# A change to a kernel

A Trainium2 kernel in raw Bass. Each change is traced through the code before it is run; then its result is given, and at the end why.

## The inputs

From the reference program:

~~~python
D_MODEL = 1024
BATCH = 1
SEQ = 256
DEPTH = 2
CHUNK = 64
HEAD_DIM = 64
D_POOL = D_MODEL // 4
POOL_WINDOWS = (2, 4, 8, 16)
N_POOL_GROUPS = len(POOL_WINDOWS)
POOL_GROUP = D_POOL // N_POOL_GROUPS
D_CHUNK = 3 * D_MODEL // 8
N_CHUNK_HEADS = D_CHUNK // HEAD_DIM
LEFT_CHUNKS = 8
BAND = (LEFT_CHUNKS + 1) * CHUNK
REL_CLIP = 128
D_SB = D_MODEL - D_POOL - D_CHUNK
N_SB_HEADS = D_SB // HEAD_DIM
SB_BLOCK = 128
D_IN = D_POOL + 3 * D_CHUNK + 3 * D_SB
D_FF = ((8 * D_MODEL // 3 + 127) // 128) * 128
N_EXPERTS = 8
TOP_K = 2
D_FF_EXPERT = D_FF
N_DENSE = (DEPTH + 1) // 2
N_MOE = DEPTH // 2
ALPHA = (2.0 * DEPTH) ** 0.25
BETA = (8.0 * DEPTH) ** -0.25
LN_EPS = 1e-5
RMS_EPS = 1e-6
NEG_INF = -1e30
GRID_W = 64
BLOCK = 128
NA_HEADS = 8
NA_ROW_K = 8
NA_COL_K = 16
SW_Q_HEADS = 8
SW_KV_HEADS = 2
SW_WINDOW = 128
DIFF_HEADS = 4
N_BRANCH = 3
BRANCH_W = 512
D_FF_2 = 2816
ROPE_THETA = 10000.0
EPS = 1e-6
NEG = -1e30
A_W = NA_HEADS * HEAD_DIM
B_QW = SW_Q_HEADS * HEAD_DIM
def setup_inputs(seed=0):
    out = dict(first_inputs(seed))
    for name, value in second_inputs(seed + 1).items():
        if name != "x":
            out[name + "_2"] = value
    return out
def setup_inputs(seed=0):
    import zlib
    import numpy as np
    out = dict(_drawn_inputs(seed))
    spreads = {}
    factors = {'pool_scale': 3.155, 'sw_sink_2': 8.0, 'diff_lambda_k1_2': 4.998, 'ffn2_post_g_2': 2.706}
    for name, (base, spread) in spreads.items():
        noise = np.random.default_rng([zlib.crc32(name.encode()), seed]).standard_normal(out[name].shape)
        drawn = base * np.exp(spread * noise) if base else spread * noise
        out[name] = __import__('jax').numpy.asarray(drawn.astype(out[name].dtype))
    for name, factor in factors.items():
        out[name] = (out[name] * factor).astype(out[name].dtype)
    return out
~~~

## The kernel

This version passes the check below. Parts that the changes do not touch are left out, as marked.

~~~python
import math
from contextlib import ExitStack
import numpy as np
import concourse.bass as bass
from concourse import mybir
# ... lines 6 to 11 stand in the diff
AX_X = mybir.AxisListType.X
P = 128
D = 1024
S = 256
TT = S // P
KD = D // P
HD = 64
N_LAYERS = 2
FF = 2816
FCH = 256
N_FCH = FF // FCH
N_EXPERTS = 8
# ... lines 24 to 42 left out
MIX = (("in", "qk0", 512, 0), ("in", "va", 512, 1024), ("in", "qk1", 512, 512), ("in", "kb", 256, 1536),
# ... lines 44 to 66 left out
def shape_constants():
    q = np.arange(S)[:, None]
    k = np.arange(S)[None, :]
    chunk_mask = np.where(k // 64 <= q // 64, 0.0, NEG)[:, ::-1]
    sb_mask = np.where(k < q, 0.0, NEG)
    sw_mask = np.where(np.abs(q - k) <= 128, 0.0, NEG)
    c0 = np.clip(q % GRID_W - 8, 0, GRID_W - 16)
    na_mask = np.where((k % GRID_W >= c0) & (k % GRID_W < c0 + 16), 0.0, NEG)[:, ::-1]
    masks = np.stack([chunk_mask, sb_mask, na_mask, sw_mask]).astype(np.float32)
    pos = np.arange(S, dtype=np.float32)
    inv = np.float32(10000.0) ** (-np.arange(0, HD, 2, dtype=np.float32) / np.float32(HD))
    ang = (pos[:, None] * inv[None, :]).astype(np.float32)
    ang = np.concatenate([ang, ang], axis=1)
    sign = np.concatenate([-np.ones(32), np.ones(32)])[None, :]
    rope = np.stack([np.cos(ang), np.sin(ang) * sign]).astype(np.float32)
    pool = np.zeros((S, 4, S), np.float64)
    for g, w in enumerate(POOL_WINDOWS):
        for t in range(S):
            lo = max(0, t - w + 1)
# ... lines 86 to 93 stand in the diff
        self.half, self.rest = half, rest
    def at(self, base):
# ... lines 96 to 100 left out
class Expert:
    def __init__(self, index, odd):
        self.index, self.odd = index, odd
# ... lines 104 to 106 left out
def program(nc, a, out):
    with ExitStack() as ctx:
        def sb(name, shape, dt=F32):
            return ctx.enter_context(nc.sbuf_tensor(name, shape, dt))
        def sem(name):
            return ctx.enter_context(nc.semaphore(name))
        with nc.sbuf_tensor("x_hi", [P, TT, D], F32R) as x_hi, \
                nc.sbuf_tensor("kept", [P, 2 * FCH], F32) as _, \
# ... lines 115 to 120 stand in the diff
        raw_a = sb("raw_a", [P, 2, 4096])
        hi_a = sb("hi_a", [P, 2, 4096], F32R)
        lo_a = sb("lo_a", [P, 2, 4096], F32R)
        with nc.sbuf_tensor("mixb", [P, TT, 3072], F32) as mixb:
            pass
        with nc.sbuf_tensor("lo_b", [P, 2, 2048], F32R) as lo_b:
            pass
        raw_b = sb("raw_b", [P, 2, 2048])
        hi_b = sb("hi_b", [P, 2048], F32R)
        x = sb("x", [P, TT, D])
        uT_hi = sb("uT_hi", [P, KD, S], F32R)
        uT_lo = sb("uT_lo", [P, KD, S], F32R)
        hT_hi = sb("hT_hi", [P, 4, S], F32R)
        hT_lo = sb("hT_lo", [P, 4, S], F32R)
        merged = sb("merged", [P, TT, D])
        vec = sb("vec", [P, 2, D])
        qkT = sb("qkT", [P, 2, 512])
        with nc.sbuf_tensor("raw_c", [P, 2048], F32) as raw_c:
            pass
        sc = sb("sc", [P, 2, TT, S])
        pT = sb("pT", [P, 2, TT, S])
        bias = sb("bias", [P, 2, TT, S])
        mask = sb("mask", [P, TT, S])
        ident = sb("ident", [P, P])
        rope = sb("rope", [P, 2, TT, HD])
        pre_g = sb("pre_g", [P, 3 * N_LAYERS * KD])
        stat = sb("stat", [P, 256])
        earlier = sb("earlier", [P, 64])
        rt = sb("rt", [P, 64])
        rt_parts = sb("rt_parts", [P, KD, 2, N_EXPERTS], F32R)
# ... lines 151 to 155 left out
        ss = stat[:, 0:8]
        rstd = stat[:, 8:16]
        sm = stat[:, 16:18]
        smb = stat[:, 204:206]
        ssb = stat[:, 200:202]
        nmean = stat[:, 148:152]
        pre_rstd = stat[:, 152:154]
        pre_q = stat[:, 154:156]
        half_pow = stat[:, 20:28]
        negmax = stat[:, 32:40].rearrange("p (s t) -> p s t", t=TT)
        psums = stat[:, 40:48].rearrange("p (s t) -> p s t", t=TT)
        esink = stat[:, 48:56].rearrange("p (s t) -> p s t", t=TT)
        rsum = stat[:, 56:64].rearrange("p (s t) -> p s t", t=TT)
        logit = stat[:, 64:80].rearrange("p (t e) -> p t e", t=TT)
        top = stat[:, 80:82]
        rank = stat[:, 208:224].rearrange("p (t e) -> p t e", t=TT)
        gates = stat[:, 104:120].rearrange("p (t e) -> p t e", t=TT)
        gsum = stat[:, 120:122]
        lam_s = stat[:, 124:126]
        lam_e = stat[:, 126:128]
        nlam = stat[:, 128:129]
        nsink = stat[:, 136:144]
        zcol = stat[:, 144:145]
        chosen = stat[:, 160:176].rearrange("p (t e) -> p t e", t=TT)
# ... lines 180 to 188 stand in the diff
        sums = rows[0:64, :, 0:512]
        def places(which):
            return tp[:, which // 2, 8 * which:8 * which + 8]
        def pick(odd):
            return (hT_hi, hT_lo)[odd][:, 2, :]
        def put(odd):
            return (hT_hi, hT_lo)[odd][:, 3, :]
        acc = ctx.enter_context(nc.psum_tensor("acc", [P, 4, 512], F32))
        pp = ctx.enter_context(nc.psum_tensor("pp", [P, TT, 512], F32))
        tp = ctx.enter_context(nc.psum_tensor("tp", [P, 2, 512], F32))
# ... lines 199 to 204 stand in the diff
        s_early = sem("s_early")
        s_earlylo = sem("s_earlylo")
# ... lines 207 to 235 left out
        s_dve = sem("s_dve")
# ... lines 237 to 271 left out
        s_slots = sem("s_slots")
# ... lines 273 to 275 left out
        s_xhi = sem("s_xhi")
# ... lines 277 to 281 left out
        s_gath = sem("s_gath")
# ... lines 283 to 361 left out
        def is_last(e):
            return isinstance(e.index, int) and e.index == N_EXPERTS - 1
# ... lines 364 to 369 left out
        def _(sp):
            n = Tally()
            sp.dma_start(ident[:, :], a["c_ident"]).then_inc(s_xin[0], 16)
# ... lines 373 to 473 left out
        def _(pe):
# ... lines 475 to 481 left out
            def group(srcs, value, bank=None):
                if bank is None:
                    bank = n["g"] % 2
                    n["g"] += 1
                if bank_free[bank] is not None:
                    pe.wait_ge(*bank_free[bank])
# ... lines 488 to 566 left out
            def project_out(width, chunks):
                pe.wait_ge(s_accfree, n["acc"]) if n["acc"] else None
                for j in range(chunks):
                    slot = take_a()
                    wh = hi_a[:, slot, 0:KD * width].rearrange("p (k n) -> p k n", k=KD)
                    wl = lo_a[:, slot, 0:KD * width].rearrange("p (k n) -> p k n", k=KD)
                    for tt in range(TT):
                        wait_tile(tt)
                        for h in range(width // 512):
                            cs = slice(h * 512, (h + 1) * 512)
                            ks, ts = list(range(KD)), slice(tt * P, (tt + 1) * P)
                            if tt == 1 and j + 1 == chunks:
                                products(acc[:, tt * 2 + j + h, :], ks[:6], ts, lambda k: wh[:, k, cs],
# ... lines 580 to 582 left out
                            mm = products(acc[:, tt * 2 + j + h, :], ks, ts, lambda k: wh[:, k, cs],
                                          lambda k: wl[:, k, cs])
# ... lines 585 to 596 stand in the diff
                        for part, src in enumerate((x_hi, x_lo)):
                            mm = nc.tensor.matmul(acc[:, bank + k // 4, (k % 4) * P:(k % 4 + 1) * P],
# ... lines 599 to 605 stand in the diff
                lhs = put(odd)[:, tt * P:(tt + 1) * P]
                for h in halves:
                    cs = slice(512 * h, 512 * (h + 1))
                    for part, src in enumerate((y_hi, y_lo)):
                        mm = nc.tensor.matmul(acc[:, bank + h, :], lhs, src[:, cs], start=(part == 0),
                                              stop=(part == 1), skip_group_check=True)
                return mm
            def ffn(experts, sparse=False, ahead=False):
                a0, b0, g0, lo0, ppv0 = n["a"], n["b"], n["g"], n["lo"], n["ppv"]
                tiles = 1 if sparse else TT
                def gate_up(c, e, j):
                    slot = (a0 + c.rest) % 2
                    pe.wait_ge(s_alo, c.at(a0 + 1))
                    opening = experts == 1 and isinstance(j, int) and j == 1
                    if c.rest == 0:
                        wait_pp()
                    else:
                        pe.wait_ge(s_ppv, c.half * 4 + (2 * c.rest - opening + ppv0))
                    if sparse and isinstance(j, int) and j == 0:
# ... lines 625 to 627 left out
                        else:
                            pe.wait_ge(s_glo, e.index + 1)
                    wh = hi_a[:, slot, :].rearrange("p (g k n) -> p g k n", g=2, k=KD)
                    wl = lo_a[:, slot, :].rearrange("p (g k n) -> p g k n", g=2, k=KD)
                    for tt in range(tiles):
                        if opening and tt == 1:
# ... lines 634 to 636 left out
                        mm = products(pp[:, tt, :], range(KD), slice(tile * P, (tile + 1) * P),
                                      lambda k: wh[:, :, k, :], lambda k: wl[:, :, k, :])
                        mm.then_inc(s_pp, TT // tiles)
                def turn(c):
                    bank = (g0 + c.rest) % 2
# ... lines 642 to 652 left out
                def part(c, kk, tt, e, j, halves=(0, 1)):
# ... lines 654 to 656 left out
                    bank = 2 * e.odd if sparse else 2 * tt
                    hb = hi_c if slot and not sparse or is_last_rows(e, j) and sparse else hi_b
                    k, ts = (slot, slice(kk * P, (kk + 1) * P)) if sparse else (2 * slot + kk,
                                                                                slice(tt * P, (tt + 1) * P))
                    for h in halves:
                        cs = slice(kk * 1024 + h * 512, kk * 1024 + (h + 1) * 512)
                        mm = split3(acc[:, bank + h, :], hT_hi[:, k, ts], hT_lo[:, k, ts], hb[:, cs],
# ... lines 664 to 671 left out
                def head():
                    gate_up(Chunk(0, 0), Expert(0, 0), 0)
                    if experts > 1:
                        turn(Chunk(0, 0))
                def side_b(c, e, j):
# ... lines 677 to 685 left out
                    if sparse and is_last(e) and isinstance(j, int) and j == N_FCH - 2:
# ... lines 687 to 693 left out
                    if not sparse or not isinstance(j, int):
                        return
# ... lines 696 to 707 stand in the diff
                        enter(c)
                        for h in range(2):
# ... lines 710 to 742 left out
            def attend(kind, src, between, behind, item):
# ... lines 744 to 759 left out
                def qk(m):
                    M = m0 + m
# ... lines 762 to 836 left out
            def mixer():
# ... lines 838 to 840 left out
                def units(count):
                    for _ in range(count):
                        m, u = n["unit"] // 4, n["unit"] % 4
                        what, which, width, _ = MIX[m]
# ... lines 845 to 848 left out
                        ts = slice(tt * P, (tt + 1) * P)
                        if what == "out":
                            bank, ks, cs = half, range(4), slice(512 * half, 512 * half + 512)
                            pe.wait_ge(s_tlo, turned[tt])
                        else:
                            bank, ks, cs = tt, range(4 * half, 4 * half + 4), slice(0, width)
                            wait_tile(tt)
                        if (what == "out" or half == 0) and fill_free[bank] is not None:
                            pe.wait_ge(*fill_free[bank])
# ... lines 858 to 915 left out
                pe.wait_ge(s_rope, n["rope"])
# ... lines 917 to 920 left out
                pe.wait_ge(s_rope, n["rope"])
# ... lines 922 to 933 left out
            def first_mixer(i):
# ... lines 935 to 937 left out
                def halves(count):
                    for _ in range(count):
# ... lines 940 to 953 left out
                        ts = slice(tt * P, (tt + 1) * P)
# ... lines 955 to 960 left out
                def out_piece():
# ... lines 962 to 969 left out
                    ts, cs = slice(tt * P, (tt + 1) * P), slice(512 * h, 512 * h + 512)
# ... lines 971 to 976 left out
                def out_rest():
# ... lines 978 to 980 left out
                    for tt in range(TT):
                        pe.wait_ge(s_tlo, turned[tt, 4])
                        ts = slice(tt * P, (tt + 1) * P)
# ... lines 984 to 1065 left out
            def router():
                wait_pp()
                pe.wait_ge(s_rlo, 1)
                for tt in range(TT):
                    ts = slice(tt * P, (tt + 1) * P)
                    if tt == 1:
                        second_tile()
                    for g in range(2):
                        pe.wait_ge(s_thi, n["uT"] - 3 + 2 * tt + g)
                        for k in range(4 * g, 4 * g + 4):
                            nc.tensor.matmul(pp[:, tt, 0:2 * N_EXPERTS], uT_hi[:, k, ts],
                                             rt_parts[:, k, :, :].rearrange("p c e -> p (c e)"), start=(k == 0),
                                             stop=False, skip_group_check=True)
                    for g in range(2):
                        pe.wait_ge(s_tlo, n["uT"] - 3 + 2 * tt + g)
                        for k in range(4 * g, 4 * g + 4):
                            mm = nc.tensor.matmul(pp[:, tt, 0:N_EXPERTS], uT_lo[:, k, ts], rt_parts[:, k, 0, :],
                                                  start=False, stop=(k == KD - 1), skip_group_check=True)
                    mm.then_inc(s_pp, 1)
# ... lines 1085 to 1091 stand in the diff
                nc.tensor.matmul(places(1), before_op, chosen[:, 1, :], start=False, stop=True)
                nc.tensor.matmul(places(2), any_op, chosen[:, 0, :], start=True, stop=False)
                nc.tensor.matmul(places(2), any_op, chosen[:, 1, :], start=False, stop=True) \
# ... lines 1095 to 1097 left out
            def turn_back():
                pe.wait_ge(s_glo, 1)
                for g in range(4):
# ... lines 1101 to 1103 left out
                    for kk in range(4):
                        mm = nc.tensor.transpose(tp[:, g % 2, kk * P:(kk + 1) * P],
                                                 x[:, tt, (k0 + kk) * P:(k0 + kk + 1) * P], ident[:, :])
                    mm.then_inc(s_back, 1)
                pe.wait_ge(s_backlo, 4)
# ... lines 1109 to 1115 stand in the diff
                start = Tally(n)
                with pe.If(full < 1):
                    ffn(N_EXPERTS, sparse=True)
                end = Tally(n)
# ... lines 1120 to 1125 stand in the diff
                n.update(end)
            pe.wait_ge(s_xin[0], 32)
            pe.sem_inc(s_bused, 2)
            for i in range(N_LAYERS):
                transpose_rows(x, at=6 if i else 4)
                first_mixer(i)
                transpose_rows(x, at=KD if i else 6, idle=20 if i else 4)
# ... lines 1133 to 1147 left out
        def _(act):
# ... lines 1149 to 1197 left out
            def gathered(odd, count):
                act.wait_ge(s_gath, count)
# ... lines 1200 to 1203 left out
            def gathered_opening():
                for h in range(2):
                    act.wait_ge((s_gathfront, s_gath)[h], 1)
# ... lines 1207 to 1216 left out
            def ffn(experts, final=False, sparse=False, scaled=False):
# ... lines 1218 to 1236 left out
                def hi_hidden(c):
# ... lines 1238 to 1240 left out
                    nc.scalar.activation(hT_hi[:, ks, :].rearrange("p k s -> p (k s)"),
                                         tp[:, (g0 + c.rest) % 2, 0:tiles * S], ACT.Copy).then_inc(s_thi, 1)
# ... lines 1243 to 1328 left out
            def soft_exp(m, kind):
                M = n["m0"] + m
# ... lines 1331 to 1334 left out
                for tt in range(TT):
                    src = acc[:, M % 2, tt * S:(tt + 1) * S] if kind == "diff" else sc[:, M % 2, tt, :]
                    last = nc.scalar.activation(sc[:, M % 2, tt, :], src, ACT.Exp,
                                                bias=negmax[:, M % 4, tt:tt + 1],
                                                accum_out=psums[:, M % 4, tt:tt + 1])
                if kind == "sw":
                    h = m // 2 + 4 * (m % 2)
                    last = nc.scalar.activation(esink[:, M % 4, :], negmax[:, M % 4, :], ACT.Exp,
                                                bias=sink[:, h:h + 1])
                last.then_inc(s_exp, 1)
            def sb_sigmoids(m):
                M = n["m0"] + m
# ... lines 1347 to 1407 left out
            def mixer(l):
# ... lines 1409 to 1415 left out
                def units(count):
                    for _ in range(count):
                        what, which, width, _ = MIX[n["unit"] // 4]
# ... lines 1419 to 1457 left out
                for tt in range(TT):
                    hi_turned(tt)
                    act.sem_inc(s_mixed, 1)
# ... lines 1461 to 1528 left out
            def norm_squares(tt):
                wait_nmean()
                squares([(x[:, tt, :], 6 + tt, nmean[:, tt:tt + 1], D ** -0.5)])
            def row_squares(tt):
                n["x"] += 1
                act.wait_ge(s_x, n["x"])
                squares([(x[:, tt, :], 2 + tt, 0.0, D ** -0.5)])
            def out_squares(tt, factor):
# ... lines 1537 to 1543 stand in the diff
            nc.scalar.activation(hi_a[:, 0, 0:2048], raw_a[:, 0, 0:2048], ACT.Copy).then_inc(s_ahalf, 1)
            landed[0] += 32
            n["a"] += 1
# ... lines 1547 to 1549 left out
            for i in range(N_LAYERS):
                if i == 0:
                    hi_halves()
                    act.wait_ge(s_rt, 16)
                    nc.scalar.activation(rt_parts[:, :, 0, :], rt[:, :].rearrange("p (k e) -> p k e", k=KD), ACT.Copy) \
# ... lines 1555 to 1558 left out
                for tt in range(TT):
                    norm_squares(tt)
                    if i == 1 and tt == 1:
                        nc.scalar.activation(x_hi[:, 0, :], x[:, 0, :], ACT.Copy).then_inc(s_xhi, 1)
                    hi_tile(tt)
                n["acc"] -= 1
                if i == 1:
                    nc.scalar.activation(x_hi[:, 1, :], x[:, 1, :], ACT.Copy).then_inc(s_xhi, 1)
                out_chunk(True)
                n["acc"] += 1
                if i == 1:
# ... lines 1570 to 1576 left out
                    with act.If(full < 1):
                        ffn(N_EXPERTS, sparse=True)
# ... lines 1579 to 1633 left out
        def _(dve):
            n = Tally()
            def link(ins):
                n["dve"] += 1
                ins.then_inc(s_dve, 1)
                dve.wait_ge(s_dve, n["dve"])
            def signal(s):
                dve.sem_inc(s, 1)
# ... lines 1642 to 1656 left out
            def lo_tile(tt, gained=False):
                for g in range(2):
# ... lines 1659 to 1662 left out
                    ks, ts = slice(4 * g, 4 * g + 4), slice(tt * P, (tt + 1) * P)
                    src = pT[:, g, :, :].rearrange("p k s -> p (k s)") if gained else tp[:, (n["g"] - 1) % 2, :]
                    nc.vector.tensor_tensor(uT_lo[:, ks, ts], src.rearrange("p (k s) -> p k s", k=4),
                                            uT_hi[:, ks, ts].bitcast(F32), ALU.subtract).then_inc(s_tlo, 1)
            def lo_turned(tt):
# ... lines 1668 to 1670 left out
                ts = slice(tt * P, (tt + 1) * P)
                nc.vector.tensor_tensor(hT_lo[:, :, ts], tp[:, 0, :].rearrange("p (k s) -> p k s", k=4),
                                        hT_hi[:, :, ts].bitcast(F32), ALU.subtract).then_inc(s_tlo, 1)
# ... lines 1674 to 1695 left out
            def write_pick(e, count):
                for tt in range(TT):
# ... lines 1698 to 1703 stand in the diff
                nc.vector.tensor_tensor(uT_lo[:, :, odd * P:(odd + 1) * P].rearrange("p (b k) s -> p b k s", b=2),
                                        acc[:, 2 * odd:2 * odd + 2, :].rearrange("p b (k s) -> p b k s", s=P), us,
# ... lines 1706 to 1714 left out
            def split_y(odd, count):
                dve.wait_ge(s_yhi, count)
# ... lines 1717 to 1719 left out
            def split_y_half(odd, count, h):
                dve.wait_ge(s_yhi, count)
# ... lines 1722 to 1724 left out
            def merge(tt, bank, e):
                dve.wait_ge(s_merged, e * 2 + 1)
                o = merged[:, tt, :].rearrange("p (h c) -> p h c", h=2)
                nc.vector.scalar_tensor_tensor(out=o, in0=acc[:, bank:bank + 2, :],
                                               scalar=gates[:, tt, bass.ds(e, 1)], in1=o, op0=ALU.mult,
                                               op1=ALU.add).then_inc(s_merged, 1)
            def ffn(experts, final=False, sparse=False, scaled=False):
# ... lines 1732 to 1780 left out
                def head():
                    if scaled:
                        wait_pre()
                    body(Chunk(0, 0), Expert(0, 0), None)
                def merge_before(tt, e):
                    dve.wait_ge(s_scat, e.index * 2 + (tt - 1))
                    merge(tt, 2 * (1 - e.odd), e.index - 1)
                def body(c, e, j):
# ... lines 1789 to 1809 left out
                    if not (sparse and is_last(e) and isinstance(j, int) and j == N_FCH - 2):
                        lo_next(c, 1)
                    if sparse and isinstance(j, int):
                        if j == 0:
# ... lines 1814 to 1819 stand in the diff
                            dve.wait_ge(s_merged, 2 * experts - 1)
                            nc.vector.scalar_tensor_tensor(out=x[:, :, :], in0=x[:, :, :], scalar=ALPHA,
                                                           in1=merged[:, :, :], op0=ALU.mult, op1=ALU.add) \
# ... lines 1823 to 1840 left out
            def norm_sum(tt, sparse=False, factor=ALPHA):
                bank = 2 - 2 * tt if sparse else 2 * tt
                for h in range(2):
                    dve.wait_ge((s_accfront, s_acc)[h][tt], n["acc"])
                    o, y = x[:, tt, 512 * h:512 * h + 512], acc[:, bank + h, :]
                    total = (sm, smb)[h][:, tt:tt + 1]
                    if sparse:
                        ins = nc.vector.scalar_tensor_tensor(out=o, in0=y, scalar=gates[:, tt, N_EXPERTS - 1:N_EXPERTS],
                                                             in1=o, op0=ALU.mult, op1=ALU.add, accum_out=total)
                    else:
                        ins = nc.vector.scalar_tensor_tensor(out=o, in0=o, scalar=factor, in1=y, op0=ALU.mult,
                                                             op1=ALU.add, accum_out=total)
                link(ins)
                nc.vector.tensor_scalar(nmean[:, tt:tt + 1], sm[:, tt:tt + 1], smb[:, tt:tt + 1], -1.0 / D * D ** -0.5,
                                        ALU.add, ALU.mult).then_inc(s_nmean, 1)
                link(nc.vector.tensor_scalar(nmean[:, 2 + tt:3 + tt], sm[:, tt:tt + 1], smb[:, tt:tt + 1], -1.0 / D,
# ... lines 1857 to 1924 left out
            def attend(kind, dst, ahead, item, done=None, opening=None, early=None):
# ... lines 1926 to 1930 left out
                def scores(m):
                    M = m0 + m
# ... lines 1933 to 1937 left out
                    if biased:
                        n["bias"] += 1
                        dve.wait_ge(s_bias, n["bias"])
# ... lines 1941 to 1962 left out
                def stick(m):
                    M = m0 + m
# ... lines 1965 to 1974 left out
                def combine(it):
                    M = m0 + 2 * it
# ... lines 1977 to 1991 left out
                def output(it):
                    I, M = i0 + it, m0 + it
# ... lines 1994 to 2052 left out
            def first_mixer(i):
# ... lines 2054 to 2068 left out
                def turned(tt, k0, src):
# ... lines 2070 to 2072 left out
                    ks, ts = slice(k0, k0 + 4), slice(tt * P, (tt + 1) * P)
                    nc.vector.tensor_tensor(uT_lo[:, ks, ts], src.rearrange("p (k s) -> p k s", k=4),
                                            uT_hi[:, ks, ts].bitcast(F32), ALU.subtract).then_inc(s_tlo, 1)
# ... lines 2076 to 2079 left out
                def out_piece():
# ... lines 2081 to 2086 left out
                    nc.vector.scalar_tensor_tensor(out=x[:, tt, cs], in0=x[:, tt, cs], scalar=ALPHA, in1=pp[:, h, :],
                                                   op0=ALU.mult, op1=ALU.add).then_inc(s_fev, 1)
# ... lines 2089 to 2173 left out
            def mixer(l, lam_init):
# ... lines 2175 to 2191 left out
                def units(count):
                    for _ in range(count):
                        m, u = n["unit"] // 4, n["unit"] % 4
                        what, which, width, _ = MIX[m]
# ... lines 2196 to 2200 left out
                        if what == "in":
# ... lines 2202 to 2207 left out
                            nc.vector.tensor_scalar(dst[:, 1, c0:c0 + width], pp[:, 1, 0:width],
                                                    factor_of(which)[:, 1:2], None, ALU.mult).then_inc(s_fev, 1)
                            evicted[which] = n["fea"], n["fev"]
                        elif what == "gate":
# ... lines 2212 to 2217 left out
                            nc.vector.scalar_tensor_tensor(out=rows[:, tt, c0:c0 + 512], in0=pp[:, tt, :],
                                                           scalar=pre_rstd[:, tt:tt + 1],
                                                           in1=vec[:, gains[which], 512 * j:512 * (j + 1)],
                                                           op0=ALU.mult, op1=ALU.add).then_inc(s_fev, 1)
# ... lines 2222 to 2226 left out
                        else:
# ... lines 2228 to 2234 left out
                            nc.vector.scalar_tensor_tensor(out=(t if which else merged)[:, tt, cs],
                                                           in0=rows[:, tt, c0:c0 + 512], scalar=1.0, in1=pp[:, half, :],
                                                           op0=ALU.add, op1=ALU.mult).then_inc(s_fev, 1)
# ... lines 2238 to 2279 left out
                def head_squares(h):
                    dve.wait_ge(s_o, n["item"] + h + 1)
                    for tt in range(TT):
                        o = head_at(tt, h)
                        link(nc.vector.scalar_tensor_tensor(out=t[:, tt, 0:P], in0=o,
                                                            scalar=1.0 / (128 * (1.0 - lam_init) ** 2), in1=o,
                                                            op0=ALU.mult, op1=ALU.mult,
                                                            accum_out=ss[:, 2 * h + tt:2 * h + tt + 1]))
                    if h >= 2:
                        signal(s_sum)
                def head_norm(tt, h):
                    o = head_at(tt, h)
                    link(nc.vector.scalar_tensor_tensor(out=o, in0=o, scalar=rstd[:, 2 * h + tt:2 * h + tt + 1],
                                                        in1=vec[:, gains["heads"], 0:P], op0=ALU.mult, op1=ALU.mult))
# ... lines 2294 to 2320 left out
                lo_tile(0)
                units(2)
                lo_tile(1)
# ... lines 2324 to 2330 stand in the diff
            signal(s_blo)
            lo_tile(0)
            n["a"], n["half"] = 1, 1
# ... lines 2334 to 2343 left out
            for i in range(N_LAYERS):
                n["layer"] = i
                if i == 0:
                    lo_halves()
                    dve.wait_ge(s_rhi, 1)
                    nc.vector.tensor_tensor(rt_parts[:, :, 1, :], rt[:, :].rearrange("p (k e) -> p k e", k=KD),
# ... lines 2350 to 2358 left out
                if i == 1:
                    def x_low(tt):
                        dve.wait_ge(s_xhi, tt + 1)
# ... lines 2362 to 2376 left out
                    link(nc.vector.tensor_tensor(c2t, c2t, earlier[:, :].unsqueeze(1).to_broadcast([P, TT, 64]),
                                                 ALU.mult))
# ... lines 2379 to 2387 left out
                    dve.wait_ge(s_place, 1)
                    link(nc.vector.scalar_tensor_tensor(out=slot_of[:, :, :],
# ... lines 2390 to 2396 stand in the diff
                    signal(s_crowd)
                    signal(s_ppv)
# ... lines 2399 to 2403 left out
                    link(nc.vector.tensor_tensor(gates[:, :, :], chosen[:, :, :], logit[:, :, :], ALU.mult))
                    link(nc.vector.tensor_reduce(gsum, gates[:, :, :], AX_X, ALU.add))
                    link(nc.vector.reciprocal(gsum, gsum))
                    link(nc.vector.tensor_tensor(gates[:, :, :], gates[:, :, :],
                                                 gsum.unsqueeze(2).to_broadcast([P, TT, 8]), ALU.mult))
                    start = Tally(n)
                    with dve.If(full < 1):
                        rest = ffn(N_EXPERTS, sparse=True)
# ... lines 2412 to 2416 left out
                    with dve.If(full > 0):
                        for g in range(4):
                            dve.wait_ge(s_backhi, g + 1)
# ... lines 2420 to 2426 stand in the diff
                else:
                    rest = ffn(1)
# ... lines 2429 to 2451 left out
        def _(g):
            n = Tally()
            def link(ins):
                n["pool"] += 1
                ins.then_inc(s_pool, 1)
                g.wait_ge(s_pool, n["pool"])
# ... lines 2458 to 2473 left out
            def load_mask(which):
                if n["maskused"]:
                    g.wait_ge(s_maskused, n["maskused"])
                g.dma_start(mask[:, :, :], a["c_masks"][which].rearrange("(t p) k -> p t k", p=P)).then_inc(s_mask, 16)
                n["mask"] += 1
            def biases(load, heads, masked=True):
# ... lines 2480 to 2486 left out
                for h in range(heads):
                    if h + 1 < heads:
                        start(h + 1)
                    k = n["bias"]
                    n["landed%d" % (k % 2)] += 16
                    g.wait_ge(s_biasl[k % 2], n["landed%d" % (k % 2)])
                    if masked:
                        nc.gpsimd.tensor_tensor(bias[:, k % 2, :, :], bias[:, k % 2, :, :], mask[:, :, :], ALU.add) \
                          .then_inc(s_bias, 1)
                    else:
                        g.sem_inc(s_bias, 1)
                    n["bias"] += 1
# ... lines 2499 to 2503 left out
            def post_norm(factor):
# ... lines 2505 to 2509 left out
                    nc.gpsimd.tensor_tensor(rstd[:, tt:tt + 1], ss[:, tt:tt + 1], half_pow[:, tt:tt + 1], ALU.pow) \
                      .then_inc(s_rstd, 1)
# ... lines 2512 to 2517 stand in the diff
                n["nb_n%d" % slot] += 1
                link(nc.gpsimd.tensor_tensor(bias[:, slot, :, :], bias[:, slot, :, :], mask[:, :, :], ALU.add))
                g.dma_start(na_bias[h].rearrange("(t p) k -> p t k", p=P), bias[:, slot, :, :]) \
# ... lines 2521 to 2523 left out
            g.dma_start(rope[:, :, :, :], a["c_rope"].rearrange("c (t p) d -> p c t d", p=P)).then_inc(s_const, 16)
            g.dma_start(earlier[:, :], a["c_earlier"]).then_inc(s_const, 16)
            g.dma_start(rt[:, :].rearrange("p (k e) -> p k e", k=KD),
# ... lines 2527 to 2538 left out
            g.wait_ge(s_zero, 2)
            g.dma_start(merged[:, :, :].rearrange("p s (g t) -> p s g t", g=4),
                        a["c_pool"].rearrange("(s p) g t -> p s g t", p=P)).then_inc(s_pw, 16)
            for i in range(N_LAYERS):
                g.dma_start(pool_w[:, :, :], a["pool_w"][i].rearrange("g c d -> c g d")).then_inc(s_pw, 16)
                load_mask(0)
                def chunk_bias(h, slot):
                    src = bass.AP(ext1.tensor, (i * CHUNK_HEADS + h) * 511, [[1, P], [P, TT], [1, S]])
                    g.dma_start(bias[:, slot, :, :], src).then_inc(s_biasl[slot], 16)
                biases(chunk_bias, CHUNK_HEADS)
                g.wait_ge(s_bias, n["bias"])
# ... lines 2550 to 2554 left out
                load_gain()
                if i == 1:
# ... lines 2557 to 2564 stand in the diff
                for k, name in enumerate(("q1", "k1", "q2", "k2")):
                    g.dma_start(lam4[:, k, :], row_bcast(a["diff_lambda_%s_2" % name][l])).then_inc(s_lam, 16)
# ... lines 2567 to 2569 left out
                for h in range(NA_HEADS):
# ... lines 2571 to 2574 left out
                    for r in range(NA_ROWS):
                        src = bass.AP(ext2.tensor, ((l * NA_HEADS + h) * 7 + r) * 127,
                                      [[1, GRID_W], [127, NA_ROWS], [1, GRID_W]])
                        dst = bias[64 * (r % 2):64 * (r % 2) + 64, slot, r // 2, :]
# ... lines 2579 to 2589 left out
                def load_na(h, slot):
                    g.dma_start(bias[:, slot, :, :], na_bias[h].rearrange("(t p) k -> p t k", p=P)) \
# ... lines 2592 to 2662 left out
~~~

## The check

Each version is built for the chip and then run in the instruction-level simulator with its race detector on. The run must end, and the outputs must be finite and agree with the reference within bounds. A version can fail by a data race, a semaphore race, a deadlock, NaN or inf, wrong values, a read of memory that it has not written, or a refusal by the build. The simulator fills memory that was never written with NaN and refuses most reads of bytes that still belong to an earlier tile.

## Change 1, to the kernel above

~~~diff
--- before.py
+++ after.py
@@ -6,6 +6,7 @@
 F32 = mybir.dt.float32
 F32R = mybir.dt.float32r
 I32 = mybir.dt.int32
+U32 = mybir.dt.uint32
 BF16 = mybir.dt.bfloat16
 ALU = mybir.AluOpType
 ACT = mybir.ActivationFunctionType
@@ -86,8 +87,9 @@
             pool[lo:t + 1, g, t] += 1.0 / min(t + 1, w)
             pool[t, g, t] -= 1.0
     slots = np.concatenate([np.broadcast_to(np.arange(P), (P, P)), np.triu(np.ones((P, P)), 1), np.ones((P, P))], axis=1)
+    tokens = np.broadcast_to(np.arange(S), (P, S))
     earlier = np.broadcast_to(np.tril(np.ones((8, 8)), -1).reshape(1, 64), (P, 64))
-    return {"c_slots": slots.astype(np.float32), "c_masks": masks, "c_rope": rope, "c_pool": pool.astype(np.float32),
+    return {"c_slots": slots.astype(np.float32), "c_tokens": np.ascontiguousarray(tokens, dtype=np.float32), "c_masks": masks, "c_rope": rope, "c_pool": pool.astype(np.float32),
             "c_ident": np.eye(P, dtype=np.float32), "c_earlier": np.ascontiguousarray(earlier, dtype=np.float32)}
 class Chunk:
     def __init__(self, half, rest):
@@ -115,6 +117,8 @@
                 nc.sbuf_tensor("x_lo", [P, TT, D], F32R) as x_lo, \
                 nc.sbuf_tensor("y_hi", [P, D], F32R) as y_hi, \
                 nc.sbuf_tensor("y_lo", [P, D], F32R) as y_lo:
+            pass
+        with nc.sbuf_tensor("before_picked", [P, 2 * D + 2 * FCH], F32) as _, nc.sbuf_tensor("picked", [P, D], F32) as picked:
             pass
         t = sb("t", [P, TT, D])
         rows = sb("rows", [P, TT, D_IN])
@@ -180,9 +184,12 @@
         slot_of = stat[:, 176:192].rearrange("p (t e) -> p t e", t=TT)
         most = stat[:, 192:193]
         crowded = sb("crowded", [P, 1], I32)
+        token_at = sb("token_at", [P, 1], U32)
         slot_ids = bias[:, 0, 0, 0:P]
         before_op = bias[:, 0, 0, P:2 * P]
         any_op = bias[:, 0, 1, 0:P]
+        token_ids = bias[:, 1, 0, :]
+        token_sum = stat[:, 194:195]
         hi_c = x_hi[:, :, :].rearrange("p t d -> p (t d)")
         def centred(tt):
             return rows[:, 0, 512 + D * tt:512 + D * (tt + 1)]
@@ -199,6 +206,11 @@
         ext1 = nc.dram_tensor("chunk_bias_rows", [12, 511], F32, kind="Internal").ap()
         na_bias = nc.dram_tensor("na_bias", [NA_HEADS, S, S], F32, kind="Internal").ap()
         ext2 = nc.dram_tensor("na_bias_rows", [112, 127], F32, kind="Internal").ap()
+        x_rows = nc.dram_tensor("x_rows", [S, D], F32, kind="Internal").ap()
+        s_xstored = sem("s_xstored")
+        s_hot = sem("s_hot")
+        s_token = sem("s_token")
+        s_picked = sem("s_picked")
         s_const = sem("s_const")
         s_zero = sem("s_zero")
         s_xin = [sem("s_xin0"), sem("s_xin1")]
@@ -585,12 +597,21 @@
                         mm.then_inc((s_accfront, s_acc)[j][tt], 1)
                 n["acc"] += 1
             n["b"] = 1
-            def gather(e, count, opening=False):
+            def turn_pick(e, count):
                 pe.wait_ge(s_pick, count)
-                one_hot, bank = pick(e.odd), 2 * e.odd
                 for tt in range(TT):
                     ts = slice(tt * P, (tt + 1) * P)
-                    nc.tensor.transpose(pp[:, 1, ts], one_hot[:, ts].bitcast(F32), ident[:, :])
+                    mm = nc.tensor.transpose(pp[:, 1, ts], pick(e.odd)[:, ts].bitcast(F32), ident[:, :])
+                mm.then_inc(s_hot, 1)
+            def turn_picked(e, following):
+                pe.wait_ge(s_picked, following * 16)
+                for k in range(KD):
+                    mm = nc.tensor.transpose(acc[:, 2 * e.odd + k // 4, (k % 4) * P:(k % 4 + 1) * P],
+                                             picked[:, k * P:(k + 1) * P], ident[:, :])
+                mm.then_inc(s_gath, 1)
+            def gather(e, count):
+                turn_pick(e, count)
+                one_hot, bank = pick(e.odd), 2 * e.odd
                 for k in range(KD):
                     ks = slice(k * P, (k + 1) * P)
                     for tt in range(TT):
@@ -599,7 +620,7 @@
                                                   src[:, tt, ks],
                                                   one_hot[:, tt * P:(tt + 1) * P],
                                                   start=(tt + part == 0), stop=(tt + part == 2), skip_group_check=True)
-                    if k == KD // 2 - 1 and opening:
+                    if k == KD // 2 - 1:
                         mm.then_inc(s_gathfront, 1)
                 mm.then_inc(s_gath, 1)
             def scatter(tt, bank, odd, halves=(0, 1)):
@@ -696,12 +717,14 @@
                     if j == 1 and not is_first(e):
                         pe.wait_ge(s_ylo, e.index)
                         scatter(0, 2 * (1 - e.odd), 1 - e.odd).then_inc(s_scat, 1)
+                    if j == 1 and not is_last(e):
+                        turn_pick(Expert(None, 1 - e.odd), e.index + 2)
                     if j == 2 and not is_first(e):
                         pe.wait_ge(s_merged, e.index * 2)
                         scatter(1, 2 * (1 - e.odd), 1 - e.odd).then_inc(s_scat, 1)
                     if j == 3 and not is_last(e):
                         pe.wait_ge(s_merged, e.index * 2 + 1)
-                        gather(Expert(None, 1 - e.odd), e.index + 2)
+                        turn_picked(Expert(None, 1 - e.odd), e.index + 1)
                 def tail(c, e, j):
                     if sparse:
                         spin(6, pp[:, 1, 0:P])
@@ -1085,7 +1108,7 @@
                 n["uT"] = n["fresh"] = n["deep"] = 0
                 pe.wait_ge(s_accfree, n["acc"])
                 spin(16, acc[:, 3, 0:P])
-                pe.wait_ge(s_slots, 48)
+                pe.wait_ge(s_slots, 64)
                 pe.wait_ge(s_chosen, 1)
                 nc.tensor.matmul(places(0), before_op, chosen[:, 0, :], start=True, stop=True)
                 nc.tensor.matmul(places(1), any_op, chosen[:, 0, :], start=True, stop=False)
@@ -1109,7 +1132,7 @@
             def moe():
                 spin(8, acc[:, 3, 0:P])
                 pe.wait_ge(s_xlo, 1)
-                gather(Expert(0, 0), 1, True)
+                gather(Expert(0, 0), 1)
                 spin(6, acc[:, 3, 0:P])
                 pe.wait_ge(s_crowd, 1)
                 full = pe.value_load(crowded[0:1, 0:1], min_val=0, max_val=1)
@@ -1120,6 +1143,7 @@
                 n.clear()
                 n.update(start)
                 with pe.If(full > 0):
+                    pe.sem_inc(s_gath, N_EXPERTS - 1)
                     turn_back()
                     ffn(N_EXPERTS)
                 n.clear()
@@ -1537,7 +1561,7 @@
                 for h in range(2):
                     act.wait_ge((s_accfront, s_acc)[h][tt], n["acc"])
                     squares([(acc[:, 2 * tt + h, :], (0, 200)[h] + tt, 0.0, D ** -0.5 / factor)])
-            act.wait_ge(s_zero, 2)
+            act.wait_ge(s_zero, 3)
             nc.scalar.activation(stat[:, 146:147], zcol, ACT.Exp)
             hi_tile(0)
             act.wait_ge(s_early, 16)
@@ -1698,6 +1722,11 @@
                     ins = nc.vector.tensor_scalar(pick(e.odd)[:, tt * P:(tt + 1) * P], slot_ids,
                                                   slot_of[:, tt, bass.ds(count, 1)], None, ALU.is_equal)
                 ins.then_inc(s_pick, 1)
+            def tokens_picked(count):
+                dve.wait_ge(s_hot, count)
+                link(nc.vector.scalar_tensor_tensor(out=bias[:, 1, 1, :], in0=pp[:, 1, 0:S], scalar=1.0, in1=token_ids,
+                                                    op0=ALU.mult, op1=ALU.mult, accum_out=token_sum))
+                nc.vector.tensor_copy(token_at[:, :], token_sum).then_inc(s_token, 1)
             def gathered(odd, count):
                 dve.wait_ge(s_ghi, count)
                 us = uT_hi[:, :, odd * P:(odd + 1) * P].rearrange("p (b k) s -> p b k s", b=2).bitcast(F32)
@@ -1814,6 +1843,8 @@
                             split_y(1 - e.odd, e.index)
                         if j == 1 and not is_last(e):
                             write_pick(Expert(None, 1 - e.odd), e.index + 1)
+                        if j == 2 and not is_last(e):
+                            tokens_picked(e.index + 2)
                         if j == 4 and not is_last(e):
                             gathered(1 - e.odd, e.index + 2)
                         if j == 4 and is_last(e):
@@ -2324,7 +2355,8 @@
             nc.vector.memset(stat[:, :], 0.0).then_inc(s_zero, 1)
             dve.wait_ge(s_zero, 1)
             nc.vector.memset(half_pow, -0.5).then_inc(s_zero, 1)
-            dve.wait_ge(s_zero, 2)
+            nc.vector.memset(token_at[:, :], 0).then_inc(s_zero, 1)
+            dve.wait_ge(s_zero, 3)
             dve.wait_ge(s_xin[0], 32)
             signal(s_rows)
             signal(s_rows)
@@ -2390,7 +2422,7 @@
                                                         in0=tp[:, 0, 0:16].rearrange("p (t e) -> p t e", t=TT),
                                                         scalar=1.0, in1=chosen[:, :, :], op0=ALU.add, op1=ALU.mult))
                     link(nc.vector.tensor_scalar(slot_of[:, :, :], slot_of[:, :, :], -1.0, None, ALU.add))
-                    dve.wait_ge(s_slots, 48)
+                    dve.wait_ge(s_slots, 64)
                     write_pick(Expert(0, 0), 0)
                     link(nc.vector.tensor_reduce(most, places(2), AX_X, ALU.max))
                     link(nc.vector.tensor_scalar(crowded[:, :], most, float(P), None, ALU.is_gt))
@@ -2420,7 +2452,9 @@
                             ks, ts = slice(g % 2 * 4, g % 2 * 4 + 4), slice(g // 2 * P, (g // 2 + 1) * P)
                             nc.vector.tensor_tensor(uT_lo[:, ks, ts], tp[:, g % 2, :].rearrange("p (k s) -> p k s", k=4),
                                                     uT_hi[:, ks, ts].bitcast(F32), ALU.subtract).then_inc(s_backlo, 1)
+                        dve.sem_inc(s_token, N_EXPERTS - 1)
                         ffn(N_EXPERTS)
+                        dve.wait_ge(s_picked, 16 * (N_EXPERTS - 1))
                         layer_norm(which=0)
                     n.clear()
                     n.update(end)
@@ -2512,6 +2546,17 @@
                 load_gain()
             def pre_norm():
                 root(2, 2, 4, RMS_EPS, s_pre)
+            def rows_of_experts():
+                for tt in range(TT):
+                    g.wait_ge(s_xhi, tt + 1)
+                    g.dma_start(x_rows[tt * P:(tt + 1) * P, :], x[:, tt, :]).then_inc(s_xstored, 16)
+                g.wait_ge(s_xstored, 16 * TT)
+                for e in range(1, N_EXPERTS):
+                    g.wait_ge(s_token, e)
+                    g.wait_ge(s_gath, e)
+                    g.indirect_dma_start(out=picked[:, :], out_offset=None, in_=x_rows,
+                                         in_offset=bass.IndirectOffsetOnAxis(ap=token_at[:, 0:1], axis=0),
+                                         bounds_check=S - 1, oob_is_err=False).then_inc(s_picked, 16)
             def store_bias(h):
                 slot = h % 2
                 g.wait_ge(s_nbld[slot], 64 * (n["nb_n%d" % slot] + 1))
@@ -2557,8 +2602,11 @@
                     g.wait_ge(s_maskused, n["maskused"])
                     for k, dst in enumerate((slot_ids, before_op, any_op)):
                         g.dma_start(dst, a["c_slots"][:, k * P:(k + 1) * P]).then_inc(s_slots, 16)
+                    g.dma_start(token_ids, a["c_tokens"]).then_inc(s_slots, 16)
                     nc.gpsimd.memset(merged[:, :, :], 0.0).then_inc(s_merged, 1)
                 layer_norm()
+                if i == 1:
+                    rows_of_experts()
                 layer_norm()
             pre_norm()
             for l in range(N_LAYERS):
~~~

### Trace

1. The hunks in order.
 - `U32` is added; a `c_tokens` constant [P, S] holds 0..255.
 - `picked` [P, D] F32 is overlaid behind 2560 floats; `token_at` [P,1] U32, `token_ids` = bias[:,1,0,:], `token_sum` = stat column 194.
 - DRAM `x_rows` and semaphores s_xstored, s_hot, s_token, s_picked.
 - PE: `turn_pick` (pp bank 1, s_hot), `turn_picked` (acc banks, s_gath); `gather` stays only for expert 0. Calls sit at j == 1 and j == 3.
 - s_slots waits go from 48 to 64. The full > 0 branch gets s_gath += 7 on PE, and s_token += 7 plus a wait for s_picked 112 on DVE.
 - s_zero gains a third increment from a memset of token_at.
 - DVE: `tokens_picked` at j == 2.
 - Pool: `rows_of_experts` between the layer norms of layer 1, and one more DMA on s_slots.

2. Where is `picked`? The first overlay is x_hi 0..2047, kept 2048..2559, x_lo 2560..4607 (floats). So picked is 2560..3583, exactly x_lo[:,0,:]. Expert 0's gather still reads x_lo. The DMA for e=1 waits `g.wait_ge(s_gath, e)`, and s_gath reaches 1 on gather's last matmul, attached to the engine instruction. On the sparse branch the overwrite follows those reads. DMA e=2 needs s_gath 2, the end of expert 1's transposes out of picked; e=7 needs 7. Closed by that wait.

3. Does x_rows hold x? Pool waits for `s_xhi` tt+1; ACT makes x_hi from the same x. Both stores share s_xstored, but the wait is for 32, the full count of both. The later in-place update of x is at the last expert's j == 4, after every s_picked wait has fed s_gath.

4. Counts. s_hot: 1 from `gather(Expert(0, 0), 1)`, then expert e adds one at j == 1, giving e+2; DVE waits for e.index + 2. s_token: expert 0 gives 1, expert 6 gives 7. s_picked: PE at expert 0 waits for 16, at expert 6 for 112. s_gath at expert 6 becomes 8. All agree.

5. Could PE's wait on s_pick at j == 1 block DVE's `write_pick` at j == 1? DVE's head passes None, and `if j == 0: split_y(...)` has no guard for expert 0, so DVE's j looks like the index of the chunk being processed. Chunk 1's body would then end before PE needs side_b(1). The driving loops are left out; the printed lines show no cycle.

6. pp bank 1: sparse gate_up writes tile 0 only, bank 0. DVE reads bank 1 after s_hot, and the next turn_pick follows through s_token, s_picked and turn_picked. The ACT lines that read the turned pick are left out; s_glo at j == 0 stands between them and the next write if they precede s_ghi.

7. Operands. One PSUM input and one SBUF input in the scalar_tensor_tensor are legal. fp32 transposes from SBUF into PSUM match turn_back. An empty slot gives token 0, so row 0 is fetched, a finite row with an all-zero column in the scatter. Token ids to 255 are exact in fp32. bias slot 1 shares the waits of slot_ids. For s_zero, Pool still waits for 2, but all three increments come from DVE's FIFO in order.

8. Now the neighbours inside `tokens_picked`:
 `link(nc.vector.scalar_tensor_tensor(... accum_out=token_sum))`
 `nc.vector.tensor_copy(token_at[:, :], token_sum)`
 The second reads what the first writes. The Trainium skill's page on VectorE says the pipeline drain does not make a same-engine read-after-write safe, and a [P,1] statistic can be read stale without a semaphore. The protection rests wholly on `link`.

9. What does `link` wait for? `n["dve"] += 1`, then `dve.wait_ge(s_dve, n["dve"])`. n is a Python tally, so the value is fixed when the line is traced. Is the expert loop traced once per expert, or run at run time? `is_last` tests `isinstance(e.index, int)`; `gates[:, tt, bass.ds(e, 1)]` and `slot_of[:, tt, bass.ds(count, 1)]` take a register index; Chunk has a `half` multiplied in `c.half * 4 + ...`, and waits are expressions such as `e.index * 2 + 1`. These show e.index as a run-time value for the middle experts, with only some experts peeled. Every printed semaphore wait of the sparse body is written in terms of e or c; none of its printed lines uses `link`.

10. Run it. Let n["dve"] be K when a loop body is traced. Its link waits for K+1. Trip 1: s_dve goes K to K+1 and the wait is real. Trip 2: s_dve is already at least K+1, so the wait for K+1 passes at once, while the scalar_tensor_tensor may still be running. The tensor_copy then reads stat column 194 with nothing ordering it after the accumulator write. With two experts per trip (odd 0 and 1), the two links wait for K+1 and K+2, and both are already met on trip 2.

11. Does another wait close it? `dve.wait_ge(s_hot, count)` is before the first instruction. Between the two instructions there is only the stale wait. No.

12. After the loop the error stays. s_dve has risen by more than n["dve"] unless left-out code corrects the tally. The links of norm_sum and layer_norm would then pass early too, for example the one before `nmean` reads sm and smb. A correction at the loop's end could repair these later waits, but not the constant inside the loop.

13. The full > 0 branch: `pe.sem_inc(s_gath, 7)` comes from the sequencer and may land before gather's last matmul completes, so Pool could overwrite x_lo early. It needs an expert with more than 128 of 256 tokens, where the mean is 64; that branch is likely not taken.

14. Weighing. Overlay, counts and the gather chain close. The fault met first is the read of token_sum behind a constant s_dve wait on the second trip of a run-time expert loop: an unordered write and read of one SBUF column, which a race detector should report before values are compared. The doubt is the left-out loop, should it be unrolled or reset s_dve. The forecast is a data race.

Verdict before the run: it fails with a data race (chance of passing: 27 in 100).

### Result

The version failed with a data race.

~~~text
RaceCondition: Single-core race (core 0)
READ(stat) without proper synchronization with prior op WRITE(stat) which is DVE instruction #538, but this READ is only synchronized with DVE instructions through #532.
Prior Instruction I-17373 : DVE TensorScalarPtr wait:S[s_hot]>=R[DVE_tmp_17370] out=[dt.float32@bias_set+768:[[1024, 128], [1, 256]], dt.float32@stat_set+194:[[256, 128], [1, 1]]] in=[dt.float32@pp_set+512:[[1024, 128], [1, 256]], 1, dt.float32@bias_set+512:[[1024, 128], [1, 256]]] op0=AluOpType.mult reverse0=False op1=AluOpType.mult reverse1=False apply_transpose=False is_tensor_scalar_addr=False is_scalar_tensor_tensor=True is_tensor_tensor_scan=False negate_second_output=False  update:S[s_dve]++1
Current Instruction I-17375 : DVE TensorCopy wait:S[s_dve]>=112 out=[dt.uint32@token_at_set:[[1, 128], [1, 1]]] in=[dt.float32@stat_set+194:[[256, 128], [1, 1]]]  update:S[s_token]++1
~~~

## Trying a fix

Steps 8 to 11 found it. DVE #538 is the token_sum write to stat column 194; the TensorCopy's fixed `S[s_dve]>=112` does not cover it, and the read is synchronized only through #532. The repair needs a per-expert count; its own semaphore also keeps s_dve equal to n["dve"]. No other printed sparse line calls link.

~~~diff
--- before.py
+++ after.py
@@ -211,4 +211,5 @@
         s_hot = sem("s_hot")
         s_token = sem("s_token")
+        s_tokensum = sem("s_tokensum")
         s_picked = sem("s_picked")
         s_const = sem("s_const")
@@ -1725,6 +1726,8 @@
             def tokens_picked(count):
                 dve.wait_ge(s_hot, count)
-                link(nc.vector.scalar_tensor_tensor(out=bias[:, 1, 1, :], in0=pp[:, 1, 0:S], scalar=1.0, in1=token_ids,
-                                                    op0=ALU.mult, op1=ALU.mult, accum_out=token_sum))
+                nc.vector.scalar_tensor_tensor(out=bias[:, 1, 1, :], in0=pp[:, 1, 0:S], scalar=1.0, in1=token_ids,
+                                               op0=ALU.mult, op1=ALU.mult,
+                                               accum_out=token_sum).then_inc(s_tokensum, 1)
+                dve.wait_ge(s_tokensum, count - 1)
                 nc.vector.tensor_copy(token_at[:, :], token_sum).then_inc(s_token, 1)
             def gathered(odd, count):
~~~

Expert 0 passes count 2 and waits for 1; expert 6 passes 8 and waits for 7, so each copy waits for its own accumulator write. The write of the next expert follows the copy through s_token, s_picked and s_hot. One more semaphore must fit under the 256 on the core, of which some are reserved. The larger risk is a fault that this one hid, in the indirect DMA, the overlay or the shared pp bank. The printed chains close, so a pass is more likely. Chance of passing: 70 in 100.

The patched version passed the check.

The run confirms that a wait rising with the expert index closes the race and that no second fault shows in the simulator; the patched version was not run on a chip. The patch cures the fault and gives up nothing of the change. The message gives #532 as the last DVE instruction ordered before the read; it does not say that `S[s_dve]>=112` is the wait that reaches it. "No other printed sparse line calls link" is false: `norm_sum` has an `if sparse` arm before `link(ins)`, though outside the printed loop body. That s_dve stays equal to `n["dve"]` rests on left-out lines.

## Why change 1 failed

The deciding rule comes from code and message: inside a run-time loop, a wait that is to cover an increment of the same trip, on a semaphore that is not reset between trips, must rise with the trip. Before the change neither `token_sum` nor its copy existed, so nothing had to order them.

A chip would be exposed too. The Trainium skill's VectorE page says the DRAIN does not order a same-engine read after write. A stale sum would fetch another expert's rows (not run).

The trace in hindsight. The forecast was right. Steps 8, 10 and 11 decided it, with step 9's reading of `e.index` as a run-time value.

Step 9, "Every printed semaphore wait of the sparse body is written in terms of e or c": `dve.wait_ge(s_merged, 2 * experts - 1)` is not. Step 9, "none of its printed lines uses `link`": the added `tokens_picked` does.

Step 13, "Pool could overwrite x_lo early": the DMA also needs s_token, raised in that branch only after the s_backhi waits. By its name s_backhi follows the transposes of `turn_back` (its ACT lines are left out), and PE issues those after expert 0's gather and completes its matmuls in order. The patched version keeps this code.

Step 12 rested on left-out lines; the patched version removes that link. Steps 5 and 6 leaned on left-out lines too. The result settles step 14's doubt about unrolling.

To carry over. When a helper that waits for a Python-side count is called in code that may be traced once and run for several trips, compute its wait value on the second trip. If the value does not grow from trip to trip and the semaphore is not reset between trips, the wait may be met before the increments of the later trips and does not cover them.
